# A change to a kernel

A Trainium2 kernel in raw Bass. Each change is traced through the code before it is run; then its result is given, and at the end why.

## The inputs

From the reference program:

~~~python
D_MODEL = 2048
BATCH = 1
SEQ = 256
DEPTH = 1
DEC_BATCH = 8
DEC_SEQ = 4
PAST_LEN = 1024
PAGE_SIZE = 128
ATTN_WIDTH = D_MODEL // 2
SSM_WIDTH = D_MODEL - ATTN_WIDTH
HEAD_DIM = 64
N_HEADS = ATTN_WIDTH // HEAD_DIM
N_KV_HEADS = 4
Q_PER_KV = N_HEADS // N_KV_HEADS
KV_WIDTH = N_KV_HEADS * HEAD_DIM
WINDOW = 128
BLOCK = 128
SSM_GROUP = 16
N_SSM_GROUPS = SSM_WIDTH // SSM_GROUP
STATE_DIM = 64
D_FF = 4 * D_MODEL
PROJ_WIDTH = ATTN_WIDTH + 2 * KV_WIDTH + SSM_WIDTH
EPS = 1e-6
NEG_INF = -1e30
DT_MIN = 1e-3
DT_MAX = 1e-1
kernel_name = 'hymba_swa_sink_s5_step'
_drawn_inputs = setup_inputs
def setup_inputs(seed: int = 0) -> dict:
    key = jax.random.key(seed)
    ks = jax.random.split(key, 32)
    f32 = jnp.float32
    nrm = lambda k, shape, s: jax.random.normal(k, shape, f32) * s
    gain = lambda k, shape: 1.0 + 0.05 * jax.random.normal(k, shape, f32)
    L = DEPTH
    G, P, H = N_SSM_GROUPS, STATE_DIM, SSM_GROUP
    a_im_base = math.pi * jnp.arange(P, dtype=f32)
    return {
        'x_prompt': nrm(ks[0], (BATCH, SEQ, D_MODEL), 1.0),
        'x_sample': nrm(ks[1], (DEC_BATCH, DEC_SEQ, D_MODEL), 1.0),
        'cache_k': nrm(ks[2], (L, DEC_BATCH, WINDOW, N_KV_HEADS, HEAD_DIM), 1.0),
        'cache_v': nrm(ks[3], (L, DEC_BATCH, WINDOW, N_KV_HEADS, HEAD_DIM), 1.0),
        'state_ssm_re': nrm(ks[4], (L, DEC_BATCH, G, P), 0.3),
        'state_ssm_im': nrm(ks[5], (L, DEC_BATCH, G, P), 0.3),
        'attn_norm_g': gain(ks[6], (L, D_MODEL)),
        'w_in': nrm(ks[7], (L, D_MODEL, PROJ_WIDTH), D_MODEL ** -0.5),
        'q_norm_g': gain(ks[8], (L, HEAD_DIM)),
        'k_norm_g': gain(ks[9], (L, HEAD_DIM)),
        'attn_sinks': nrm(ks[10], (L, N_HEADS), 1.0),
        'ssm_A_re': -0.5 + 0.01 * jax.random.normal(ks[11], (L, G, P), f32),
        'ssm_A_im': a_im_base + 0.01 * jax.random.normal(ks[12], (L, G, P), f32),
        'ssm_log_dt': jax.random.uniform(ks[13], (L, G), f32, math.log(DT_MIN), math.log(DT_MAX)),
        'ssm_B_re': nrm(ks[14], (L, G, P, H), (2 * H) ** -0.5),
        'ssm_B_im': nrm(ks[15], (L, G, P, H), (2 * H) ** -0.5),
        'ssm_C_re': nrm(ks[16], (L, G, H, P), (2 * P) ** -0.5),
        'ssm_C_im': nrm(ks[17], (L, G, H, P), (2 * P) ** -0.5),
        'ssm_D': nrm(ks[18], (L, SSM_WIDTH), 1.0),
        'w_glu': nrm(ks[19], (L, SSM_WIDTH, SSM_WIDTH), SSM_WIDTH ** -0.5),
        'b_glu': nrm(ks[20], (L, SSM_WIDTH), 0.01),
        'attn_out_g': gain(ks[21], (L, ATTN_WIDTH)),
        'ssm_out_g': gain(ks[22], (L, SSM_WIDTH)),
        'w_out': nrm(ks[23], (L, D_MODEL, D_MODEL), D_MODEL ** -0.5),
        'mlp_norm_g': gain(ks[24], (L, D_MODEL)),
        'w_mlp_up': nrm(ks[25], (L, D_MODEL, D_FF), D_MODEL ** -0.5),
        'w_mlp_down': nrm(ks[26], (L, D_FF, D_MODEL), D_FF ** -0.5),
    }
def setup_inputs(seed=0):
    import zlib
    import numpy as np
    out = dict(_drawn_inputs(seed))
    spreads = {}
    factors = {'q_norm_g': 2.949, 'ssm_A_re': 18.937, 'b_glu': 24.761}
    for name, (base, spread) in spreads.items():
        noise = np.random.default_rng([zlib.crc32(name.encode()), seed]).standard_normal(out[name].shape)
        drawn = base * np.exp(spread * noise) if base else spread * noise
        out[name] = __import__('jax').numpy.asarray(drawn.astype(out[name].dtype))
    for name, factor in factors.items():
        out[name] = (out[name] * factor).astype(out[name].dtype)
    return out
~~~

## The kernel

This version passes the check below. Parts that the changes do not touch are left out, as marked.

~~~python
from contextlib import ExitStack
import concourse.bass as bass
import numpy as np
from concourse import mybir
F32 = mybir.dt.float32
F32R = mybir.dt.float32r
ALU = mybir.AluOpType
ACT = mybir.ActivationFunctionType
AX = mybir.AxisListType
D_MODEL, SEQ, DEC_BATCH, DEC_SEQ = 2048, 256, 8, 4
ATTN_WIDTH = SSM_WIDTH = D_MODEL // 2
HEAD_DIM, N_KV_HEADS, Q_PER_KV, WINDOW = 64, 4, 4, 128
N_HEADS = N_KV_HEADS * Q_PER_KV
# ... lines 14 to 18 left out
P = 128
SAMPLE = DEC_BATCH * DEC_SEQ
TOK = SEQ + SAMPLE
KT = D_MODEL // P
# ... lines 23 to 25 left out
NCHUNK = SEQ // CHUNK
MASKED = -1e30
STEP_K, STEP_N = 2, 512
STEP_COLS = STEP_K * STEP_N
OUTS = STEP_N // P
SLOTS = 4
GROUP_STEPS = KT // STEP_K
HALF_STEPS = GROUP_STEPS // 2
S_U0, S_KV, S_U1, S_Q0, S_Q1 = 0, 8, 16, 24, 32
S_WA = 40
S_GLU = S_WA + 4 * HALF_STEPS
S_WS = S_GLU + 2 * HALF_STEPS
S_MLP = S_WS + 4 * HALF_STEPS
N_BLOCKS = 4
BLOCK_STEPS = 8 * GROUP_STEPS
# ... lines 41 to 53 stand in the diff
UNIT = {name: i for i, (name, _) in enumerate(UNITS)}
N_UNITS = len(UNITS)
STEPS_AT_END = {"g_u0": S_KV, "g_kv": S_U1, "g_u1": S_Q0, "g_q0": S_Q1, "g_q1": S_WA}
for _g in range(4):
    STEPS_AT_END[f"wa{_g}"] = S_WA + HALF_STEPS * (_g + 1)
    STEPS_AT_END[f"ws{_g}"] = S_WS + HALF_STEPS * (_g + 1)
    STEPS_AT_END[f"up{_g}"] = S_MLP + GROUP_STEPS * (_g + 1)
    if _g < 2:
        STEPS_AT_END[f"glu{_g}"] = S_GLU + HALF_STEPS * (_g + 1)
def steps_at_end(unit):
    if unit < N_UNITS:
        return STEPS_AT_END.get(UNITS[unit][0])
    return S_MLP + GROUP_STEPS * (4 + unit - N_UNITS + 1)
def small_units(unit):
    return sum(name not in STEPS_AT_END and name != "none" for name, _ in UNITS[:unit + 1])
def evacuations(unit):
    return sum(n for _, n in UNITS[unit % 2:unit + 1:2]) + len(
        range(N_UNITS + (unit - N_UNITS) % 2, unit + 1, 2))
SMALL = {}
def _small_columns():
    at = 0
    for name, width in (("g_in", KT), ("g_mlp", KT), ("g_attn", QT), ("g_ssm", QT), ("d_skip", QT),
                        ("b_glu", QT), ("g_q", 1), ("g_k", 1), ("sink_rows", 2),
                        ("sinks", N_HEADS), ("a_re", PAIRS), ("a_im", PAIRS), ("log_dt", PAIRS),
                        ("h0", 2 * PAIRS * DEC_BATCH), ("eps", 1)):
        SMALL[name] = slice(at, at + width)
        at += width
    return at
N_SMALL = _small_columns()
CONST = {"ident": slice(0, 128), "ones": slice(128, 256), "head_mean": slice(256, 384),
# ... lines 84 to 90 stand in the diff
    with ctx:
        place = [16512]
        def sb(name, cols, dt=F32, at=None):
            if at is None:
                at = place[0]
# ... lines 96 to 101 left out
        w_raw, _ = sb("w_raw", SLOTS * STEP_COLS)
        w_hi, _ = sb("w_hi", SLOTS * STEP_COLS, F32R)
        w_lo, _ = sb("w_lo", SLOTS * STEP_COLS, F32R)
        h_t, _ = sb("h_t", KT * TOK)
# ... lines 106 to 109 left out
        kv_t, _ = sb("kv_t", T4)
        v_tok, _ = sb("v_tok", 3 * KV_WIDTH)
        c_w, at_c = sb("c_w", 2 * PAIRS * 32)
        b_w, at_bw = sb("b_w", 2 * QT * P)
        powers, _ = sb("powers", 3 * PAIRS * CHUNK)
        t_1, at_t1 = sb("t_1", 2 * 16 * CHUNK)
        t_2, _ = sb("t_2", 2 * 16 * CHUNK)
        sq, at_sq = sb("sq", T4)
        au, _ = sb("au", T4)
        small, _ = sb("small", N_SMALL)
        const, _ = sb("const", N_CONST)
        r_b, _ = sb("r_b", TOK)
        ssq, _ = sb("ssq", TOK)
        stat, _ = sb("stat", 49)
        last_0, _ = sb("last_0", 2 * 16 * 9)
        x_g, _ = sb("x_g", KT * TOK, at=at_b)
        x_sq, _ = sb("x_sq", KT * TOK, at=at_b + 4 * KT * TOK)
        b_nat, _ = sb("b_nat", 2 * 1024, at=at_q)
        b_bar, _ = sb("b_bar", 2 * 1024, at=at_c)
        states, _ = sb("states", 2 * 16 * TOK, at=at_b)
        v_cache, _ = sb("v_cache", DEC_BATCH * KV_WIDTH, at=at_bw)
        a_hi_end = at_a + 4 * QT * 2 * TOK
        k_cache, _ = sb("k_cache", 2 * DEC_BATCH * WINDOW, at=at_a)
        s_samp, _ = sb("s_samp", 4 * 160, at=at_a + 8192)
        pt_samp, _ = sb("pt_samp", 512, at=at_a + 8192 + 2560)
        pt_new, _ = sb("pt_new", 512, at=at_a + 8192 + 2560 + 2048)
        at_bias = at_a + 8192 + 2560 + 2048 + 2048
        sample_bias, _ = sb("sample_bias", 4 * SAMPLE_KEYS, at=at_bias)
        samp_o, _ = sb("samp_o", 2 * P, at=at_bias + 2560)
        q_blk, _ = sb("q_blk", 2 * DEC_BATCH * 32, at=a_hi_end + 6144 + 6144)
        disc, _ = sb("disc", 14 * PAIRS, at=at_sq)
        ssq_part, _ = sb("ssq_part", TOK, at=at_t1)
        last_1, _ = sb("last_1", 2 * 16 * 9, at=at_bw)
        s_head, _ = sb("s_head", 4 * 384, at=a_hi_end)
        pt_head, _ = sb("pt_head", 2 * 4 * 384, at=a_hi_end + 6144)
        t_b, _ = sb("t_b", 2 * T4, at=at_q)
        s_relu, _ = sb("s_relu", 2 * T4, at=at_u)
        psum = ctx.enter_context(nc.psum_tensor("psum", [P, 8, 512], F32))
# ... lines 148 to 153 left out
        a4 = mov_a[:, :].rearrange("p (k h t) -> p k h t", h=2, t=TOK)
        b4 = mov_b[:, :].rearrange("p (k h t) -> p k h t", h=2, t=TOK)
# ... lines 156 to 168 left out
        sq3 = sq[:, :].rearrange("p (k t) -> p k t", t=TOK)
        au3 = au[:, :].rearrange("p (k t) -> p k t", t=TOK)
        st4 = states[:, :].rearrange("p (r j t) -> p r j t", r=2, t=TOK)
# ... lines 172 to 181 left out
        so3 = samp_o[:, :].rearrange("p (g c) -> p g c", g=2)
# ... lines 183 to 190 left out
        def gain(name, tiles, width=TOK):
            at = SMALL[name]
            return small[:, at.start + tiles.start:at.start + tiles.stop].unsqueeze(2) \
                .to_broadcast([P, tiles.stop - tiles.start, width])
        def over_tiles(ap, n):
            return ap.unsqueeze(1).to_broadcast([P, n, TOK])
        def banks(unit, n=OUTS, cols=TOK):
            b = 4 * (unit % 2)
            return psum[:, b:b + n, 0:cols]
# ... lines 200 to 212 left out
        psum_full = sem("psum_full")
        evacuated = [sem("evacuated_even"), sem("evacuated_odd")]
# ... lines 215 to 232 left out
        q_ready = sem("q_ready")
# ... lines 234 to 239 left out
        mix_raw = sem("mix_raw")
        mix_squared = sem("mix_squared")
        mix_gained = sem("mix_gained")
        mix_hi = sem("mix_hi")
        mix_lo = sem("mix_lo")
        mix_summed = sem("mix_summed")
# ... lines 246 to 258 left out
        last_copied = sem("last_copied")
        q_blk_zero = sem("q_blk_zero")
        block = ctx.enter_context(nc.Block())
        def unit_free(pe, unit, past=0):
            if unit >= 2:
                pe.wait_ge(evacuated[unit % 2], past * 4 + evacuations(unit - 2))
        def unit_full(eng, unit, past=0):
            steps = steps_at_end(unit)
            if steps is None:
                eng.wait_ge(psum_full, small_units(unit))
            else:
                eng.wait_ge(step_used, past * BLOCK_STEPS + steps)
        def unit_read(eng, unit, past=0):
            eng.wait_ge(evacuated[unit % 2], past * 4 + evacuations(unit))
        @block.sync
        def _(sp):
# ... lines 275 to 305 left out
            sp.dma_start(outs["vc"][:, :, :], ins["vc"][:, DEC_SEQ:WINDOW, :]).then_inc(stored, 16)
# ... lines 307 to 314 left out
            for half, kept in enumerate((last_0, last_1)):
                sp.wait_ge(last_copied, half + 1)
# ... lines 317 to 323 left out
        def _(act):
            def hi_part(n, past=0):
                act.wait_ge(raw_loaded[n % SLOTS], past * (16 * BLOCK_STEPS // SLOTS) + (n // SLOTS + 1) * 16)
                if n >= SLOTS:
                    act.wait_ge(step_used, past * BLOCK_STEPS + n - SLOTS + 1)
                nc.scalar.activation(hi3[:, n % SLOTS, :], raw3[:, n % SLOTS, :], ACT.Copy) \
                    .then_inc(hi_split, 1)
            def hi_parts(steps, past=0):
                for n in steps:
                    hi_part(n, past)
# ... lines 334 to 339 left out
            for k in range(4):
                act.wait_ge(x_gained, k + 1)
                nc.scalar.activation(a4[:, 4 * k:4 * k + 4, 0, :], xg3[:, 4 * k:4 * k + 4, :], ACT.Copy) \
                    .then_inc(x_hi, 1)
                hi_part(k)
            nc.scalar.activation(x_sq[:, :], h_t[:, :], ACT.Square).then_inc(x_squared, 1)
            def root(unit, mean):
                unit_full(act, unit)
                nc.scalar.activation(r_b[:, :], banks(unit, 1)[:, 0, :], ACT.Sqrt, bias=eps, scale=mean) \
                    .then_inc(evacuated[unit % 2], 1)
            hi_parts(range(4, 10))
            root(UNIT["rms_x"], 1.0 / D_MODEL)
            u = UNIT["b_turn"]
# ... lines 353 to 361 stand in the diff
                                         banks(u).rearrange("p (j r) t -> p j r t", r=2), ACT.Copy) \
# ... lines 363 to 372 stand in the diff
            act.wait_ge(c_loaded, 16)
            nc.scalar.mul(c4[:, 1, :, :], c4[:, 1, :, :], -1.0).then_inc(c_ready, 1)
            def head_scale(unit, dst, n):
                unit_full(act, unit)
                nc.scalar.activation(dst, banks(unit, n), ACT.Ln, bias=eps).then_inc(evacuated[unit % 2], 1)
            u = UNIT["kv_aux"]
            head_scale(u, sq3[:, 0:2, :], 2)
            b0 = 4 * (u % 2)
            nc.scalar.activation(v_tok[:, 0:512], psum[:, b0 + 2, 0:512], ACT.Copy).then_inc(evacuated[u % 2], 1)
            nc.scalar.activation(v_tok[0:SAMPLE, 512:768], psum[0:SAMPLE, b0 + 3, 0:256], ACT.Copy) \
                .then_inc(evacuated[u % 2], 1)
            unit_read(act, u)
            nc.scalar.activation(sq3[:, 0:2, :], sq3[:, 0:2, :], ACT.Exp, scale=-0.5).then_inc(rsqrt_ready, 1)
            hi_parts(range(28, 36))
            unit_read(act, UNIT["g_q0"])
            act.wait_ge(k_ready, 1)
            nc.scalar.activation(sq3, q3[:, 0:4, :], ACT.Square).then_inc(squared, 1)
            hi_parts(range(36, 40))
            head_scale(UNIT["qn0"], sq3, 4)
            unit_read(act, UNIT["qn0"])
            nc.scalar.activation(sq3, sq3, ACT.Exp, scale=-0.5).then_inc(rsqrt_ready, 1)
            hi_parts(range(40, 44))
            unit_read(act, UNIT["g_q1"])
            nc.scalar.activation(au3, q3[:, 4:8, :], ACT.Square).then_inc(squared, 1)
            head_scale(UNIT["qn1"], au3, 4)
            unit_read(act, UNIT["qn1"])
            nc.scalar.activation(au3, au3, ACT.Exp, scale=-0.5).then_inc(rsqrt_ready, 1)
            def exps(i):
# ... lines 401 to 407 left out
                for blk, cols in ((0, slice(0, 128)), (1, slice(128, 384))):
# ... lines 409 to 413 left out
            def soft_scale(n_softmax):
                act.wait_ge(sum_inverted, n_softmax + 1)
                if n_softmax == 1:
                    for b in range(4):
                        scaled = nc.scalar.activation(ss3[:, b, :], ss3[:, b, :], ACT.Copy,
                                                      scale=stat[:, 40 + b:41 + b])
                    scaled.then_inc(probs_ready, 1)
                    return
                for blk, cols in ((0, slice(0, 128)), (1, slice(128, 384))):
                    for b in range(4):
                        at = 16 + 4 * blk + b
                        scaled = nc.scalar.activation(sh3[:, b, cols], sh3[:, b, cols], ACT.Copy,
                                                      scale=stat[:, at:at + 1])
                scaled.then_inc(probs_ready, 1)
            def pt_out(i):
                u = UNIT[f"pt{i}"]
                unit_full(act, u)
                if i >= 2 and i % 2 == 0:
# ... lines 432 to 441 stand in the diff
                    act.wait_ge(last_copied, 2)
# ... lines 443 to 478 stand in the diff
            unit_read(act, UNIT["y0"])
            nc.scalar.activation(u3[:, 0:4, :], u3[:, 0:4, :], ACT.Gelu_apprx_tanh).then_inc(gelu_ready, 1)
            hi_parts(range(56, 60))
            unit_read(act, UNIT["y1"])
            nc.scalar.activation(u3[:, 4:8, :], u3[:, 4:8, :], ACT.Gelu_apprx_tanh).then_inc(gelu_ready, 1)
            for m in range(2):
                act.wait_ge(gelu_ready, m + 1)
                nc.scalar.activation(a4[:, 8 + 4 * m:12 + 4 * m, 0, :], u3[:, 4 * m:4 * m + 4, :], ACT.Copy) \
                    .then_inc(g_hi, 1)
            for m in range(2):
                hi_parts(range(60 + 4 * m, 64 + 4 * m))
                u = UNIT[f"glu{m}"]
                unit_full(act, u)
                if m == 0:
                    act.wait_ge(added, 4)
                for o in range(4):
                    at = SMALL["b_glu"].start + 4 * m + o
# ... lines 496 to 502 stand in the diff
                act.wait_ge(added, 4 + g + 1)
                act.wait_ge(h_summed, g) if g else act.wait_ge(mix_summed, 4)
                nc.scalar.activation(sq3, h3[:, 4 * g:4 * g + 4, :], ACT.Square).then_inc(h_squared, 1)
                act.wait_ge(h_gained, g + 1)
                nc.scalar.activation(a4[:, 4 * g:4 * g + 4, 0, :], au3, ACT.Copy).then_inc(h_hi, 1)
            for g in range(4):
                if g:
                    hi_parts(range(68 + 4 * g, 72 + 4 * g))
                h_parts(g)
            def mlp_hi(group, past=0, last=False):
                n = S_MLP + GROUP_STEPS * group + SLOTS
                hi_parts(range(n, n + GROUP_STEPS - (SLOTS if last else 0)), past)
            def relu_part(g, past=0, before=0):
                act.wait_ge(hid_ready, past * 4 + (before + g + 1))
                nc.scalar.activation(b4[:, 4 * g:4 * g + 4, 0, :], sr4[:, g % 2, :, :], ACT.Copy) \
# ... lines 518 to 532 left out
        def _(dve):
# ... lines 534 to 549 left out
            def tt(out, x, y, op):
                return nc.vector.tensor_tensor(out, x, y, op)
# ... lines 552 to 596 left out
            tt(ci, ci, inv, ALU.mult).then_inc(disc_ready, 1)
            def gain_x(k):
                dve.wait_ge(x_loaded[k], 16)
                tt(xg3[:, 4 * k:4 * k + 4, :], h3[:, 4 * k:4 * k + 4, :], gain("g_in", slice(4 * k, 4 * k + 4)),
                   ALU.mult).then_inc(x_gained, 1)
            def lo_x(k):
                dve.wait_ge(x_hi, k + 1)
                tt(a4[:, 4 * k:4 * k + 4, 1, :], xg3[:, 4 * k:4 * k + 4, :],
                   a4[:, 4 * k:4 * k + 4, 0, :].bitcast(F32), ALU.subtract).then_inc(x_lo, 1)
# ... lines 606 to 620 left out
            def project_out(name, dst):
                u = UNIT[name]
                unit_full(dve, u)
                tt(dst, banks(u), over_tiles(r_b[:, :], OUTS), ALU.mult).then_inc(evacuated[u % 2], 1)
            one_over_root(UNIT["rms_x"])
            project_out("g_u0", u3[:, 0:4, :])
            def multiply_add(dst, re, im, src, t1, t2, final=False):
                link(tt(t1, re, src, ALU.mult))
                link(tt(t2, im, src, ALU.mult))
                dve.wait_ge(dve_done, own[0] - 1)
                link(tt(dst, dst, t1, ALU.add))
                linked()
                if final:
                    tt(dst, dst, t2[:, ::-1, :, :], ALU.add).then_inc(scanned, 1)
                    return
                link(tt(dst, dst, t2[:, ::-1, :, :], ALU.add))
                linked()
            a3 = pw4[:, :, :, 0]
            def by_pair(j0, n):
                re = a3[:, 0, j0:j0 + 16].unsqueeze(1).unsqueeze(3).to_broadcast([P, 2, 16, n])
                im = a3[:, 1:3, j0:j0 + 16].unsqueeze(3).to_broadcast([P, 2, 16, n])
                return re, im
            prompt = st4[:, :, :, 0:SEQ].rearrange("p r j (c s) -> p r j c s", s=CHUNK)
            sample = st4[:, :, :, SEQ:TOK].rearrange("p r j (n i) -> p r j n i", i=DEC_SEQ)
            def scan_sample(half):
                re, im = by_pair(16 * half, DEC_BATCH)
                for i in range(DEC_SEQ):
                    src = h0v[:, :, 16 * half:16 * half + 16, :] if i == 0 else sample[:, :, :, :, i - 1]
                    multiply_add(sample[:, :, :, :, i], re, im, src, t1v[:, :, :, 0:DEC_BATCH],
                                 t2v[:, :, :, 0:DEC_BATCH])
            def scan_inside(half, steps):
                re, im = by_pair(16 * half, NCHUNK)
                for s in steps:
                    multiply_add(prompt[:, :, :, :, s], re, im, prompt[:, :, :, :, s - 1], t1v, t2v)
            def scan_across(half, chunks):
                js = slice(16 * half, 16 * half + 16)
                re = pw4[:, 0, js, :].unsqueeze(1).to_broadcast([P, 2, 16, CHUNK])
                im = pw4[:, 1:3, js, :]
# ... lines 659 to 681 stand in the diff
                dve.wait_ge(rsqrt_ready, 2 + m)
                nc.vector.scalar_tensor_tensor(q3[:, 4 * m:4 * m + 4, :], q3[:, 4 * m:4 * m + 4, :],
                                               stat[:, 48:49], buf, ALU.mult, ALU.mult).then_inc(q_ready, 1)
            dve.wait_ge(q_blk_zero, 1)
            dve.wait_ge(q_ready, 2)
            for half in range(2):
                rows = slice(64 * half, 64 * half + 64)
                for g in range(2):
                    src = q3[rows, 4 * g:4 * g + 4, SEQ:TOK].rearrange("p r (n i) -> p n r i", i=DEC_SEQ)
                    dst = qb4[rows, g, :, 16 * half:16 * half + 16].rearrange("p n (r i) -> p n r i", i=DEC_SEQ)
                    copied = nc.vector.tensor_copy(dst, src)
            copied.then_inc(qblk_ready, 1)
            def y_out(half):
                u = UNIT[f"y{half}"]
                unit_full(dve, u)
                for o in range(4):
                    q = 4 * half + o
                    at = SMALL["d_skip"].start + q
                    done = nc.vector.scalar_tensor_tensor(u3[:, q, :], u3[:, q, :], small[:, at:at + 1],
                                                          banks(u)[:, o, :], ALU.mult, ALU.add)
                done.then_inc(evacuated[u % 2], 1)
            delta = const[:, CONST["delta"]]
            def soft_max(i):
                u = UNIT[f"sc{i}"]
                unit_full(dve, u)
                for b in range(4):
                    t, half = 2 * i + b // 2, b % 2
                    head = (2 * (t // 4) + half) * Q_PER_KV + t % 4
                    biased = nc.vector.scalar_tensor_tensor(sh3[:, b, :], delta, SLOPES[head],
                                                            banks(u, 4, 384)[:, b, :], ALU.mult, ALU.add)
                biased.then_inc(evacuated[u % 2], 1)
                unit_read(dve, u)
                link(nc.vector.tensor_reduce(stat[:, 0:4], sh3[:, :, 0:128], AX.X, ALU.max))
                link(nc.vector.tensor_reduce(stat[:, 4:8], sh3[:, :, 128:384], AX.X, ALU.max))
                linked()
                m = stat[:, 0:8].rearrange("p (k b) -> p k b", k=2)
                at = SMALL["sinks"].start + 4 * i
                sink = small[:, at:at + 4].unsqueeze(1).to_broadcast([P, 2, 4])
                link(tt(m, m, sink, ALU.max))
                linked()
                link(nc.vector.tensor_scalar(stat[:, 8:16], stat[:, 0:8], -1.0, None, ALU.mult))
                linked()
                tt(stat[:, 24:32].rearrange("p (k b) -> p k b", k=2), sink,
                   stat[:, 8:16].rearrange("p (k b) -> p k b", k=2), ALU.add).then_inc(max_ready, 1)
            def invert_sum(n_softmax):
                dve.wait_ge(exp_ready, n_softmax)
                link(tt(stat[:, 16:24], stat[:, 16:24], stat[:, 24:32], ALU.add))
                linked()
                nc.vector.reciprocal(stat[:, 16:24], stat[:, 16:24]).then_inc(sum_inverted, 1)
            def sample_max():
                u = UNIT["ssc"]
                unit_full(dve, u)
                dve.wait_ge(bias_loaded, 16)
                bias = sample_bias[:, :].rearrange("p (b s) -> p b s", b=4)
                tt(ss3, banks(u, 4, SAMPLE_KEYS), bias, ALU.add).then_inc(evacuated[u % 2], 1)
                unit_read(dve, u)
                link(nc.vector.tensor_reduce(stat[:, 32:36], ss3, AX.X, ALU.max))
                linked()
                sink = small[:, SMALL["sink_rows"]].unsqueeze(2).to_broadcast([P, 2, 2])
# ... lines 741 to 743 left out
                link(nc.vector.tensor_scalar(stat[:, 36:40], stat[:, 32:36], -1.0, None, ALU.mult))
                linked()
                tt(stat[:, 44:48].rearrange("p (g b) -> p g b", g=2), sink,
                   stat[:, 36:40].rearrange("p (g b) -> p g b", g=2), ALU.add).then_inc(max_ready, 1)
            def invert_sample_sum():
                dve.wait_ge(exp_ready, 2)
# ... lines 750 to 758 stand in the diff
                else:
                    link(nc.vector.tensor_reduce(ssq_part[:, :], sq3.rearrange("p k t -> p t k"), AX.X, ALU.add))
                    linked()
                    tt(ssq[:, :], ssq[:, :], ssq_part[:, :], ALU.add).then_inc(mix_summed, 1)
                    dve.wait_ge(mix_summed, m + 1)
            def mix_lo_part(m, dst, hi):
                dve.wait_ge(mix_hi, m + 1)
                dve.wait_ge(mix_gained, m + 1)
                tt(dst, au3, hi.bitcast(F32), ALU.subtract).then_inc(mix_lo, 1)
            def attention_out(g):
                u = UNIT[f"pv{g}"]
# ... lines 770 to 781 stand in the diff
                for k in range(done[0], min(done[0] + n, 2 * (CHUNK - 1))):
                    if k < CHUNK - 1:
                        scan_inside(1, [k + 1])
                    else:
                        scan_across(1, [k - CHUNK + 2])
                done[0] += n
            soft_max(0)
            sample_max()
# ... lines 790 to 805 stand in the diff
            scan_more(2)
            def scale_out(name, m):
                u = UNIT[name]
                unit_full(dve, u)
                if m >= 2:
                    dve.wait_ge(added, m - 1)
                tt(tb4[:, m % 2, :, :], banks(u), over_tiles(r_b[:, :], OUTS), ALU.mult) \
                    .then_inc(evacuated[u % 2], 1)
            one_over_root(UNIT["rms_a"])
            scale_out("wa0", 0)
            scan_more(4)
            scale_out("wa1", 1)
            scan_more(4)
            scale_out("wa2", 2)
            scan_more(4)
            scale_out("wa3", 3)
            scan_more(30)
            lo_parts(range(56, 60))
            y_out(1)
            for m in range(2):
                dve.wait_ge(g_hi, m + 1)
                tt(a4[:, 8 + 4 * m:12 + 4 * m, 1, :], u3[:, 4 * m:4 * m + 4, :],
                   a4[:, 8 + 4 * m:12 + 4 * m, 0, :].bitcast(F32), ALU.subtract).then_inc(g_lo, 1)
            for m in range(2):
                lo_parts(range(60 + 4 * m, 64 + 4 * m))
# ... lines 831 to 837 stand in the diff
            def residual_out(g):
                scale_out(f"ws{g}", 4 + g)
                dve.wait_ge(added, 4 + g + 1)
                if g == 0:
# ... lines 842 to 844 left out
                tt(au3, h3[:, 4 * g:4 * g + 4, :], gain("g_mlp", slice(4 * g, 4 * g + 4)), ALU.mult) \
                    .then_inc(h_gained, 1)
                dve.wait_ge(h_squared, g + 1)
                if g == 0:
                    unit_full(dve, UNIT["rms_s"])
                    nc.vector.tensor_reduce(ssq[:, :], sq3.rearrange("p k t -> p t k"), AX.X, ALU.add) \
                        .then_inc(h_summed, 1)
                else:
                    link(nc.vector.tensor_reduce(ssq_part[:, :], sq3.rearrange("p k t -> p t k"), AX.X, ALU.add))
# ... lines 854 to 856 left out
                tt(a4[:, 4 * g:4 * g + 4, 1, :], au3, a4[:, 4 * g:4 * g + 4, 0, :].bitcast(F32), ALU.subtract) \
# ... lines 858 to 862 left out
            def mlp_lo(group, past=0, last=False):
                n = S_MLP + GROUP_STEPS * group + SLOTS
                lo_parts(range(n, n + GROUP_STEPS - (SLOTS if last else 0)), past)
            def up_out(unit, g, past=0, split_before=0):
                unit_full(dve, unit, past)
                if g >= 2:
                    dve.wait_ge(hid_lo, past * 4 + (split_before + g - 1))
                nc.vector.tensor_scalar(sr4[:, g % 2, :, :], banks(unit), 0.0, None, ALU.max) \
                    .then_inc(evacuated[unit % 2], 1)
# ... lines 872 to 874 left out
            def down_out(g, past=0):
# ... lines 876 to 878 left out
                tt(tb4[:, g % 2, :, :], banks(unit), over_tiles(r_b[:, :], OUTS), ALU.mult) \
                    .then_inc(evacuated[unit % 2], 1)
# ... lines 881 to 898 left out
        def _(pool):
# ... lines 900 to 905 left out
            def tt(out, x, y, op):
                return nc.gpsimd.tensor_tensor(out, x, y, op)
# ... lines 908 to 948 left out
            def copy_last(half):
# ... lines 950 to 954 left out
                copied.then_inc(last_copied, 1)
# ... lines 956 to 986 left out
        def _(pe):
            def mm(out, lhs_t, rhs, start=True, stop=True):
                return nc.tensor.matmul(out, lhs_t, rhs, start=start, stop=stop)
            def gemm(unit, first_step, n_steps, mov, tile0, past=0, past_units=0, ready=None, part=None):
                part = part or range(n_steps)
                if part.start == 0:
                    unit_free(pe, unit, past_units)
                for i in part:
                    n = first_step + i
                    pe.wait_ge(lo_split[n % SLOTS], past * (BLOCK_STEPS // SLOTS) + (n // SLOTS + 1))
                    for kk in range(STEP_K):
                        k = STEP_K * i + kk
                        if ready:
                            ready(k)
                        for o in range(OUTS):
                            out = banks(unit)[:, o, :]
                            w_h = hi4[:, n % SLOTS, kk, o * P:(o + 1) * P]
                            w_l = lo4[:, n % SLOTS, kk, o * P:(o + 1) * P]
                            x_h, x_l = mov[:, tile0 + k, 0, :], mov[:, tile0 + k, 1, :]
                            mm(out, w_h, x_h, start=k == 0, stop=False)
                            mm(out, w_h, x_l, start=False, stop=False)
                            last_mm = mm(out, w_l, x_h, start=False, stop=k == n_steps * STEP_K - 1)
                    last_mm.then_inc(step_used, 1)
            def parts_ready(signal, before=0):
                def ready(k):
                    if k % 4 == 0:
                        pe.wait_ge(signal, before + k // 4 + 1)
                return ready
            def sum_over_features(unit, signal, count):
# ... lines 1016 to 1025 stand in the diff
                        j = 16 * half + 2 * k + jj
                        rows = slice(32 * (j % 4), 32 * (j % 4) + 32)
                        for r in range(2):
                            done = mm(banks(u)[:, 2 * jj + r, :], bw4[rows, r, j // 4, :], u3[rows, j // 4, :])
                    done.then_inc(psum_full, 1)
            def project_states(half):
# ... lines 1032 to 1035 left out
                for o in range(4):
                    for jj in range(4):
                        j = 16 * half + 4 * o + jj
                        out = psum[32 * jj:32 * jj + 32, 4 * (u % 2) + o, 0:TOK]
                        for r in range(2):
                            done = mm(out, c4[:, r, j, :], st4[:, r, j % 16, :], start=r == 0, stop=r == 1)
                done.then_inc(psum_full, 1)
            def head_means(name, squares, n):
                u = UNIT[name]
                unit_free(pe, u)
                for k in range(n):
                    done = mm(banks(u)[:, k, :], head_mean, squares[:, k, :])
                return done
            def scores(i):
                u = UNIT[f"sc{i}"]
                unit_free(pe, u)
                for b in range(4):
                    t, rows = 2 * i + b // 2, slice(64 * (b % 2), 64 * (b % 2) + 64)
                    out = banks(u, 4, 384)[:, b, :]
# ... lines 1055 to 1057 left out
            def turn_probs(i, n_softmax):
# ... lines 1059 to 1061 left out
                for b in range(4):
                    for k in range(3):
                        cols = slice(128 * k, 128 * k + 128)
                        done = nc.tensor.transpose(banks(u, 4, 384)[:, b, cols], sh3[:, b, cols], ident)
                done.then_inc(psum_full, 1)
            def attend(g):
                u = UNIT[f"pv{g}"]
                unit_free(pe, u)
                unit_read(pe, UNIT[f"pt{2 * g}"])
                unit_read(pe, UNIT[f"pt{2 * g + 1}"])
                for r in range(4):
                    for half in range(2):
                        rows = slice(64 * half, 64 * half + 64)
                        cols = slice(64 * (2 * g + half), 64 * (2 * g + half) + 64)
                        probs = pt4[:, r // 2, 2 * (r % 2) + half, :]
                        out = psum[rows, 4 * (u % 2) + r, 0:SEQ]
# ... lines 1078 to 1081 left out
            gemm(UNIT["g_u0"], S_U0, GROUP_STEPS, a4, 0, ready=parts_ready(x_lo), part=range(6))
            pe.wait_ge(const_loaded, 16)
            sum_over_features(UNIT["rms_x"], x_summed, 1)
            u = UNIT["b_turn"]
            unit_free(pe, u)
            pe.wait_ge(bbar_ready, 1)
            for r in range(2):
                for q in range(QT):
                    turned = nc.tensor.transpose(
                        banks(u, 4, 512)[:, 2 * r + q // 4, (q % 4) * P:(q % 4 + 1) * P],
# ... lines 1092 to 1102 stand in the diff
            b0 = 4 * (UNIT["kv_aux"] % 2)
            for g in range(2):
                for t in range(2):
                    nc.tensor.transpose(psum[:, b0 + 2, t * KV_WIDTH + g * P:t * KV_WIDTH + (g + 1) * P],
                                        kv3[:, 2 + g, t * P:(t + 1) * P], ident)
                turned = nc.tensor.transpose(psum[0:SAMPLE, b0 + 3, g * P:(g + 1) * P],
                                             kv3[:, 2 + g, SEQ:TOK], ident)
            turned.then_inc(psum_full, 1)
            gemm(UNIT["g_q0"], S_Q0, GROUP_STEPS, a4, 0)
            gemm(UNIT["g_q1"], S_Q1, GROUP_STEPS, a4, 0, part=range(4))
            pe.wait_ge(squared, 2)
            head_means("qn0", sq3, 4).then_inc(psum_full, 1)
            gemm(UNIT["g_q1"], S_Q1, GROUP_STEPS, a4, 0, part=range(4, GROUP_STEPS))
            pe.wait_ge(squared, 3)
            head_means("qn1", au3, 4).then_inc(psum_full, 1)
            pe.wait_ge(k_ready, 1)
            pe.wait_ge(q_ready, 1)
            scores(0)
            u = UNIT["ssc"]
            unit_free(pe, u)
            pe.wait_ge(qblk_ready, 1)
            pe.wait_ge(kc_loaded, 16)
            for g in range(2):
                for n in range(DEC_BATCH):
                    out = psum[32 * (n % 4):32 * (n % 4) + 32, 4 * (u % 2) + 2 * g + n // 4, :]
                    mm(out[:, 0:WINDOW], qb4[:, g, n, :], kc4[:, g, n, :])
# ... lines 1129 to 1138 stand in the diff
            for b in range(4):
                nc.tensor.transpose(psum[:, 4 * (u % 2), b * P:(b + 1) * P], ss3[:, b, 0:WINDOW], ident)
                turned = nc.tensor.transpose(psum[0:SAMPLE, 4 * (u % 2) + 1, b * P:(b + 1) * P],
# ... lines 1142 to 1151 stand in the diff
            unit_read(pe, UNIT["spt"])
            pe.wait_ge(vc_loaded, 16)
            for g in range(2):
                for half in range(2):
                    cols = slice(64 * (2 * g + half), 64 * (2 * g + half) + 64)
                    out = psum[64 * half:64 * half + 64, 4 * (u % 2) + g, 0:P]
                    mm(out, v3[0:SAMPLE, 2, cols], ptn[0:SAMPLE, g, :, half, :], stop=False)
                    for n in range(DEC_BATCH):
                        done = mm(out[:, 16 * n:16 * n + 16], vc3[:, n, cols], pts[:, g, n, half, :],
                                  start=False, stop=n == DEC_BATCH - 1)
# ... lines 1162 to 1166 left out
            gemm(UNIT["wa0"], S_WA, HALF_STEPS, a4, 0, ready=parts_ready(mix_lo))
            sum_over_features(UNIT["rms_a"], mix_summed, 2)
            for g in range(1, 4):
                gemm(UNIT[f"wa{g}"], S_WA + HALF_STEPS * g, HALF_STEPS, a4, 0)
            project_states(1)
            gemm(UNIT["glu0"], S_GLU, HALF_STEPS, a4, QT, ready=parts_ready(g_lo))
            gemm(UNIT["glu1"], S_GLU + HALF_STEPS, HALF_STEPS, a4, QT)
            gemm(UNIT["ws0"], S_WS, HALF_STEPS, b4, 0, ready=parts_ready(mix_lo, 2))
            sum_over_features(UNIT["rms_s"], mix_summed, 4)
            for g in range(1, 4):
                gemm(UNIT[f"ws{g}"], S_WS + HALF_STEPS * g, HALF_STEPS, b4, 0)
            for g in range(2):
                gemm(UNIT[f"up{g}"], S_MLP + GROUP_STEPS * g, GROUP_STEPS, a4, 0,
# ... lines 1180 to 1238 left out
    put("g_attn", _tiles(x["attn_out_g"][0][head_order], QT))
    put("g_ssm", _tiles(x["ssm_out_g"][0], QT))
# ... lines 1241 to 1276 left out
    before = np.where(j >= i, -(i + P - j), MASKED)
# ... lines 1278 to 1281 left out
    for n4, half, r, i, g, nb in np.ndindex(4, 2, Q_PER_KV, DEC_SEQ, 2, 2):
# ... lines 1283 to 1312 left out
~~~

## The check

Each version is built for the chip and then run in the instruction-level simulator with its race detector on. The run must end, and the outputs must be finite and agree with the reference within bounds. A version can fail by a data race, a semaphore race, a deadlock, NaN or inf, wrong values, a read of memory that it has not written, or a refusal by the build. The simulator fills memory that was never written with NaN and refuses most reads of bytes that still belong to an earlier tile.

## Change 1, to the kernel above

~~~diff
--- before.py
+++ after.py
@@ -41,13 +41,13 @@
 N_STEPS = S_MLP + N_BLOCKS * BLOCK_STEPS
 POOL_SPLITS = range(12, S_WA + 16)
 UNITS = (
-    [("g_u0", 1), ("rms_x", 1), ("none", 0), ("b_turn", 1), ("g_kv", 1), ("bu0_0", 1)]
-    + [x for k in range(1, 8) for x in (("none", 0), (f"bu0_{k}", 1))]
-    + [("g_u1", 1), ("kv_aux", 3), ("g_q0", 1), ("g_q1", 1), ("qn0", 1), ("qn1", 1),
-       ("sc0", 1), ("ssc", 1), ("y0", 1), ("bu1_0", 1), ("bu1_1", 1), ("pt0", 1), ("sc1", 1),
-       ("bu1_2", 1), ("bu1_3", 1), ("spt", 2), ("pt1", 1), ("bu1_4", 1), ("bu1_5", 1),
-       ("sc2", 1), ("bu1_6", 1), ("bu1_7", 1), ("pv0", 1), ("spv", 1), ("pt2", 1), ("sc3", 1), ("pt3", 1),
-       ("pv1", 1), ("wa0", 1), ("rms_a", 1), ("wa1", 1), ("wa2", 1), ("wa3", 1), ("y1", 1),
+    [("g_u0", 1), ("rms_x", 1), ("none", 0), ("b_turn", 1)]
+    + [(f"bu0_{k}", 1) for k in range(8)]
+    + [("g_kv", 1), ("g_u1", 1), ("kv_aux", 3), ("g_q0", 1), ("none", 0), ("g_q1", 1), ("qn0", 1),
+       ("qn1", 1), ("sc0", 1), ("ssc", 1), ("y0", 1)]
+    + [(f"bu1_{k}", 1) for k in range(8)]
+    + [("pt0", 1), ("sc1", 1), ("spt", 2), ("pt1", 1), ("sc2", 1), ("pv0", 2), ("spv", 1), ("pt2", 1),
+       ("sc3", 1), ("pt3", 1), ("none", 0), ("pv1", 2), ("wa0", 1), ("rms_a", 1), ("wa1", 1), ("wa2", 1), ("wa3", 1), ("y1", 1),
        ("glu0", 1), ("glu1", 1), ("ws0", 1), ("rms_s", 1), ("ws1", 1), ("ws2", 1), ("ws3", 1),
        ("up0", 1), ("up1", 1), ("rms_h", 1), ("up2", 1), ("up3", 1)]
 )
@@ -84,7 +84,7 @@
          "delta": slice(384, 768)}
 N_CONST = 768
 SAMPLE_KEYS = WINDOW + SAMPLE
-ACROSS_BEFORE_Q1 = 11
+ACROSS_BEFORE_Q1 = 16
 SLOPES = [2.0 ** (-8.0 * (h + 1) / N_HEADS) for h in range(N_HEADS)]
 def build_program(nc, ins, outs):
     ctx = ExitStack()
@@ -353,9 +353,9 @@
             unit_full(act, u)
             nc.scalar.activation(b_w[:, :].rearrange("p (b n) -> p b n", b=4), banks(u, 4, 512), ACT.Copy) \
                 .then_inc(evacuated[u % 2], 1)
-            hi_parts(range(10, 14))
-            def bu_out(half, ks):
-                for k in ks:
+            hi_parts(range(10, 12))
+            def bu_out(half):
+                for k in range(0, 8, 2):
                     u = UNIT[f"bu{half}_{k}"]
                     unit_full(act, u)
                     nc.scalar.activation(st4[:, :, 2 * k:2 * k + 2, :].rearrange("p r j t -> p j r t"),
@@ -363,10 +363,8 @@
                         .then_inc(evacuated[u % 2], 1)
             act.wait_ge(powers_ready, 1)
             act.wait_ge(x_summed, 1)
-            for k in range(6):
-                bu_out(0, [k])
-                hi_part(14 + k)
-            bu_out(0, [6, 7])
+            bu_out(0)
+            hi_parts(range(12, 20))
             unit_read(act, UNIT["g_kv"])
             nc.scalar.activation(sq3[:, 0:2, :], kv3[:, 0:2, :], ACT.Square).then_inc(squared, 1)
             hi_parts(range(20, 28))
@@ -432,10 +430,21 @@
                     unit_full(act, UNIT["pv0"])
                 nc.scalar.activation(pt4[:, i % 2, :, :], banks(u, 4, 384), ACT.Copy) \
                     .then_inc(evacuated[u % 2], 1)
-            def mix_parts(m, dst):
-                act.wait_ge(mix_raw, m + 1)
-                if m:
-                    act.wait_ge(mix_summed, m)
+            def attention_squares(g):
+                u = UNIT[f"pv{g}"]
+                unit_full(act, u)
+                act.wait_ge(mix_summed, g) if g else act.wait_ge(q_ready, 1)
+                nc.scalar.activation(sq3[:, :, 0:SEQ], banks(u, 4, SEQ), ACT.Square).then_inc(evacuated[u % 2], 1)
+                unit_read(act, UNIT["spv"])
+                nc.scalar.activation(sq3[:, :, SEQ:TOK].rearrange("p r (n i) -> p r n i", i=DEC_SEQ),
+                                     so3[:, g, :].rearrange("p (n r i) -> p r n i", r=Q_PER_KV, i=DEC_SEQ),
+                                     ACT.Square).then_inc(mix_squared, 1)
+            def attention_hi(g):
+                act.wait_ge(mix_gained, g + 1)
+                nc.scalar.activation(a4[:, 4 * g:4 * g + 4, 0, :], au3, ACT.Copy).then_inc(mix_hi, 1)
+            def ssm_parts(m, dst):
+                act.wait_ge(mix_raw, m - 1)
+                act.wait_ge(mix_summed, m)
                 nc.scalar.activation(sq3, au3, ACT.Square).then_inc(mix_squared, 1)
                 act.wait_ge(mix_gained, m + 1)
                 if m == 2:
@@ -443,36 +452,35 @@
                 nc.scalar.activation(dst, au3, ACT.Copy).then_inc(mix_hi, 1)
             exps(0)
             exps(1)
+            unit_full(act, UNIT["y0"])
+            act.wait_ge(last_copied, 1)
+            bu_out(1)
             soft_scale(0)
             soft_scale(1)
-            unit_full(act, UNIT["y0"])
-            act.wait_ge(last_copied, 1)
-            bu_out(1, range(0, 2))
             pt_out(0)
             exps(2)
-            bu_out(1, range(2, 4))
-            soft_scale(2)
             u = UNIT["spt"]
             unit_full(act, u)
             b0 = 4 * (u % 2)
             nc.scalar.activation(pt_samp[:, :], psum[:, b0, 0:512], ACT.Copy).then_inc(evacuated[u % 2], 1)
             nc.scalar.activation(pt_new[0:SAMPLE, :], psum[0:SAMPLE, b0 + 1, 0:512], ACT.Copy) \
                 .then_inc(evacuated[u % 2], 1)
+            soft_scale(2)
             pt_out(1)
-            bu_out(1, range(4, 6))
             exps(3)
-            bu_out(1, range(6, 8))
-            soft_scale(3)
             u = UNIT["spv"]
             unit_full(act, u)
             nc.scalar.activation(so3, psum[:, 4 * (u % 2):4 * (u % 2) + 2, 0:P], ACT.Copy) \
                 .then_inc(evacuated[u % 2], 1)
-            mix_parts(0, a4[:, 0:4, 0, :])
+            attention_squares(0)
+            soft_scale(3)
+            attention_hi(0)
             pt_out(2)
             exps(4)
             soft_scale(4)
             pt_out(3)
-            mix_parts(1, a4[:, 4:8, 0, :])
+            attention_squares(1)
+            attention_hi(1)
             hi_parts(range(44, 48))
             root(UNIT["rms_a"], 1.0 / ATTN_WIDTH)
             hi_parts(range(48, 56))
@@ -496,7 +504,7 @@
                     gate = nc.scalar.activation(tb4[:, m, o, :], banks(u)[:, o, :], ACT.Sigmoid,
                                                 bias=small[:, at:at + 1])
                 gate.then_inc(evacuated[u % 2], 1)
-                mix_parts(2 + m, b4[:, 4 * m:4 * m + 4, 0, :])
+                ssm_parts(2 + m, b4[:, 4 * m:4 * m + 4, 0, :])
             hi_parts(range(68, 72))
             root(UNIT["rms_s"], 1.0 / SSM_WIDTH)
             def h_parts(g):
@@ -659,23 +667,32 @@
                 for c in chunks:
                     carry = prompt[:, :, :, c - 1, CHUNK - 1].unsqueeze(3).to_broadcast([P, 2, 16, CHUNK])
                     multiply_add(prompt[:, :, :, c, :], re, im, carry, t1v, t2v, final=c == NCHUNK - 1)
+            def bu_out(half):
+                for k in range(1, 8, 2):
+                    u = UNIT[f"bu{half}_{k}"]
+                    unit_full(dve, u)
+                    nc.vector.tensor_copy(st4[:, :, 2 * k:2 * k + 2, :].rearrange("p r j t -> p j r t"),
+                                          banks(u).rearrange("p (j r) t -> p j r t", r=2)) \
+                        .then_inc(evacuated[u % 2], 1)
             def states_there(half):
                 unit_read(dve, UNIT[f"bu{half}_6"])
                 unit_read(dve, UNIT[f"bu{half}_7"])
             dve.wait_ge(powers_ready, 1)
+            bu_out(0)
             states_there(0)
+            scan_sample(0)
+            scan_inside(0, range(1, 6))
             project_out("g_kv", kv3)
-            scan_sample(0)
-            scan_inside(0, range(1, 10))
+            scan_inside(0, range(6, 14))
             project_out("g_u1", u3[:, 4:8, :])
             dve.wait_ge(rsqrt_ready, 1)
             nc.vector.scalar_tensor_tensor(kv3[:, 0:2, :], kv3[:, 0:2, :], small[:, SMALL["g_k"]],
                                            sq3[:, 0:2, :], ALU.mult, ALU.mult).then_inc(k_ready, 1)
             link(nc.vector.tensor_scalar(stat[:, 48:49], small[:, SMALL["g_q"]], HEAD_DIM ** -0.5, None, ALU.mult))
-            scan_inside(0, range(10, 16))
-            scan_across(0, range(1, 4))
+            scan_inside(0, range(14, 16))
+            scan_across(0, range(1, 8))
             project_out("g_q0", q3[:, 0:4, :])
-            scan_across(0, range(4, ACROSS_BEFORE_Q1))
+            scan_across(0, range(8, ACROSS_BEFORE_Q1))
             project_out("g_q1", q3[:, 4:8, :])
             scan_across(0, range(ACROSS_BEFORE_Q1, CHUNK))
             for m, buf in ((0, sq3), (1, au3)):
@@ -750,9 +767,8 @@
                 link(tt(stat[:, 40:44], stat[:, 40:44], stat[:, 44:48], ALU.add))
                 linked()
                 nc.vector.reciprocal(stat[:, 40:44], stat[:, 40:44]).then_inc(sum_inverted, 1)
-            def mix_gain(m, name):
+            def mix_sum(m):
                 dve.wait_ge(mix_squared, m + 1)
-                tt(au3, au3, gain(name, slice(4 * (m % 2), 4 * (m % 2) + 4)), ALU.mult).then_inc(mix_gained, 1)
                 if m % 2 == 0:
                     nc.vector.tensor_reduce(ssq[:, :], sq3.rearrange("p k t -> p t k"), AX.X, ALU.add) \
                         .then_inc(mix_summed, 1)
@@ -770,12 +786,14 @@
                 if g:
                     dve.wait_ge(mix_lo, g)
                 unit_full(dve, u)
-                nc.vector.tensor_copy(au3[:, :, 0:SEQ], banks(u, 4, SEQ)).then_inc(evacuated[u % 2], 1)
+                tt(au3[:, :, 0:SEQ], banks(u, 4, SEQ), gain("g_attn", slice(4 * g, 4 * g + 4), SEQ), ALU.mult) \
+                    .then_inc(evacuated[u % 2], 1)
                 unit_read(dve, UNIT["spv"])
-                nc.vector.tensor_copy(au3[:, :, SEQ:TOK].rearrange("p r (n i) -> p r n i", i=DEC_SEQ),
-                                      so3[:, g, :].rearrange("p (n r i) -> p r n i", r=Q_PER_KV, i=DEC_SEQ)) \
-                    .then_inc(mix_raw, 1)
-                mix_gain(g, "g_attn")
+                tt(au3[:, :, SEQ:TOK].rearrange("p r (n i) -> p r n i", i=DEC_SEQ),
+                   so3[:, g, :].rearrange("p (n r i) -> p r n i", r=Q_PER_KV, i=DEC_SEQ),
+                   gain("g_attn", slice(4 * g, 4 * g + 4), DEC_BATCH).unsqueeze(3)
+                   .to_broadcast([P, Q_PER_KV, DEC_BATCH, DEC_SEQ]), ALU.mult).then_inc(mix_gained, 1)
+                mix_sum(g)
                 mix_lo_part(g, a4[:, 4 * g:4 * g + 4, 1, :], a4[:, 4 * g:4 * g + 4, 0, :])
             done = [0]
             def scan_more(n):
@@ -790,16 +808,22 @@
             y_out(0)
             invert_sum(1)
             invert_sample_sum()
-            soft_max(1)
-            invert_sum(3)
-            soft_max(2)
-            invert_sum(4)
+            dve.wait_ge(last_copied, 1)
+            bu_out(1)
             states_there(1)
             scan_sample(1)
+            soft_max(1)
+            scan_more(1)
+            invert_sum(3)
+            scan_more(4)
+            soft_max(2)
+            scan_more(1)
+            invert_sum(4)
+            scan_more(1)
             attention_out(0)
+            scan_more(2)
+            soft_max(3)
             scan_more(1)
-            soft_max(3)
-            scan_more(2)
             invert_sum(5)
             scan_more(4)
             attention_out(1)
@@ -831,7 +855,9 @@
                 unit_read(dve, UNIT[f"glu{m}"])
                 dve.wait_ge(mix_lo, 2 + m)
                 tt(au3, u3[:, 4 * m:4 * m + 4, :], tb4[:, m, :, :], ALU.mult).then_inc(mix_raw, 1)
-                mix_gain(2 + m, "g_ssm")
+                dve.wait_ge(mix_squared, 2 + m + 1)
+                tt(au3, au3, gain("g_ssm", slice(4 * m, 4 * m + 4)), ALU.mult).then_inc(mix_gained, 1)
+                mix_sum(2 + m)
                 mix_lo_part(2 + m, b4[:, 4 * m:4 * m + 4, 1, :], b4[:, 4 * m:4 * m + 4, 0, :])
             lo_parts(range(68, 72))
             one_over_root(UNIT["rms_s"])
@@ -1016,10 +1042,10 @@
                 unit_free(pe, unit)
                 pe.wait_ge(signal, count)
                 mm(banks(unit, 1)[:, 0, :], ones, ssq[:, :]).then_inc(psum_full, 1)
-            def project_pairs(half, ks):
+            def project_pairs(half):
                 unit_read(pe, UNIT["b_turn"])
                 unit_read(pe, UNIT[f"g_u{half}"])
-                for k in ks:
+                for k in range(8):
                     u = UNIT[f"bu{half}_{k}"]
                     unit_free(pe, u)
                     for jj in range(2):
@@ -1092,11 +1118,8 @@
                         bbar4[:, r, 4 * q:4 * q + 4, :].rearrange("p j c -> p (j c)"), ident)
             turned.then_inc(psum_full, 1)
             gemm(UNIT["g_u0"], S_U0, GROUP_STEPS, a4, 0, part=range(6, GROUP_STEPS))
-            gemm(UNIT["g_kv"], S_KV, GROUP_STEPS, a4, 0, part=range(2))
-            for k in range(6):
-                project_pairs(0, [k])
-                gemm(UNIT["g_kv"], S_KV, GROUP_STEPS, a4, 0, part=range(k + 2, k + 3))
-            project_pairs(0, [6, 7])
+            project_pairs(0)
+            gemm(UNIT["g_kv"], S_KV, GROUP_STEPS, a4, 0)
             gemm(UNIT["g_u1"], S_U1, GROUP_STEPS, a4, 0)
             pe.wait_ge(squared, 1)
             head_means("kv_aux", sq3, 2)
@@ -1129,10 +1152,9 @@
                     done = mm(out[:, WINDOW:WINDOW + SAMPLE], qb4[:, g, n, :], kv3[:, g, SEQ:TOK])
             done.then_inc(psum_full, 1)
             project_states(0)
-            project_pairs(1, range(0, 2))
+            project_pairs(1)
             turn_probs(0, 1)
             scores(1)
-            project_pairs(1, range(2, 4))
             u = UNIT["spt"]
             unit_free(pe, u)
             pe.wait_ge(probs_ready, 2)
@@ -1142,10 +1164,8 @@
                                              ss3[:, b, WINDOW:WINDOW + SAMPLE], ident)
             turned.then_inc(psum_full, 1)
             turn_probs(1, 3)
-            project_pairs(1, range(4, 6))
             pe.wait_ge(q_ready, 2)
             scores(2)
-            project_pairs(1, range(6, 8))
             attend(0)
             u = UNIT["spv"]
             unit_free(pe, u)
~~~

### Trace

1. Hunks in order.
   - UNITS is reordered: `bu*_k` become contiguous, "none" entries move, and `pv0`/`pv1` now count 2 evacuations.
   - `ACROSS_BEFORE_Q1` goes from 11 to 16.
   - ACT `bu_out` takes even k only, and hi steps 12..19 follow it.
   - ACT gains `attention_squares`, `attention_hi` and `ssm_parts`, and its middle sequence is reordered.
   - The DVE gains `bu_out` for odd k, and its scans are redistributed.
   - `mix_gain` becomes `mix_sum`, and `attention_out` multiplies straight from PSUM.
   - The DVE softmax and scan order changes, and the glu part applies its gain inline.
   - PE `project_pairs` runs all eight k at once, before `g_kv` and before `turn_probs(0, 1)`.

2. Unit numbers: b_turn 3, bu0_0..7 = 4..11, g_kv 12, g_u1 13, kv_aux 14, g_q0 15, none 16, g_q1 17, qn0 18, qn1 19, sc0 20, ssc 21, y0 22, bu1_0..7 = 23..30, pt0 31, sc1 32, spt 33, pt1 34, sc2 35, pv0 36, spv 37, pt2 38, sc3 39, pt3 40, none 41, pv1 42, wa0 43, rms_a 44. PE issues its small units in that order wherever its lines are printed, so the `small_units` thresholds match `psum_full`.

3. Can the two `bu_out` functions mix parity increments? In half 0, even k sits in units 4, 6, 8, 10 (ACT, banks 0-3) and odd k in 5, 7, 9, 11 (DVE, banks 4-7). In half 1, even k is odd-numbered (23, 25, 27, 29) and odd k even-numbered. Each parity has one evacuating engine, and unit u+2 is filled only after u is evacuated. `states_there` reads both counts, through k=6 and k=7. That closes.

4. Does the DVE overwrite `x_g` or `x_sq`, which alias `states`? PE consumed every `x_lo` in g_u0, and waited `x_summed` in rms_x, before filling bu0_1. `unit_full(dve, bu0_1)` therefore orders the write behind them. For half 1, `y_out(0)` waited for y0, and `dve.wait_ge(last_copied, 1)` covers the copy.

5. Does the weight pipeline stall?
   - hi 11 needs `step_used` 8, the end of g_u0, which PE reaches before the pairs.
   - hi 12 follows `bu_out(0)`, and PE does not need step 12 before the pairs.
   - hi 35 needs 32, the end of g_q0.
   - g_q1 (17) needs g_q0 (15) evacuated. The DVE does this after `scan_across(0, range(1, 8))`, which needs nothing from g_q1.
   - hi 36..39 need 33..36, given by `part=range(4)`.
   - Pool's order around `powers_ready` is left out.

6. Is the scan complete? Inside covers 1..5, 6..13, 14..15. Across covers 1..7 and 8..15, so the final step with c = 15 lies before g_q1, and the later range(16, 16) is empty. `scan_more` calls total 1+4+1+1+2+1+4 = 14, followed by 2, 4, 4, 4 and 30. The clamp at 30 finishes them.

7. Can the attention middle deadlock? bu1_0 needs ssc evacuated and bu1_1 needs y0 evacuated. Both evacuations precede `bu_out(1)` on the DVE. ACT does `bu_out(1)` before `soft_scale(0)`, whose `sum_inverted` 1 comes before the DVE's `bu_out(1)`. Then pt0 waits bu1_6 and sc1 waits bu1_7. `soft_scale(3)` wants `sum_inverted` 4, given by `invert_sum(4)` before `attention_out(0)`. `attention_hi(0)` wants `mix_gained` 1, which the DVE gives without needing `mix_squared`. pt2 waits both pv0 evacuations, and both precede what they feed. No cycle appears.

8. Are the buffers in `mov_a` safe? `samp_o` is at bytes 17408..18431 from `at_a`, inside tile 7's lo half (17280..18431). The next to write there after the spv copy is `mix_lo_part(1, ...)`, after `mix_squared` 2 and `mix_gained` 2, so both readers are done. Tiles 0..3 end at 9216 and touch `k_cache` and `s_samp`, whose PE reads ended before spt was full. ACT waited for that.

9. `sq3` and `au3`: `act.wait_ge(mix_summed, g) if g else act.wait_ge(q_ready, 1)` protects `sq3` from both earlier DVE reads. `au3` is rewritten for g=1 only after `mix_lo` 1, which follows `mix_hi` 1. In `ssm_parts`, m=2 waits `mix_raw` 1 and m=3 waits 2, which matches the two remaining increments. The broadcast gain has shape [P, 4, 8, 4], equal to the output view and within three free dimensions.

10. Who reads pv0's banks? ACT has `unit_full(act, u)` and then `nc.scalar.activation(sq3[:, :, 0:SEQ], banks(u, 4, SEQ), ACT.Square)`. The DVE has `unit_full(dve, u)` and then `tt(au3[:, :, 0:SEQ], banks(u, 4, SEQ), gain(...))`. For g=0, u=36: both read banks 0-3, all partitions, columns 0..255. For g=1, u=42: the same four banks again.

11. Does anything order these reads? For g=0, ACT holds `q_ready` 1 and its own spv copy. The DVE holds `unit_full`, and its `unit_read(spv)` comes after the PSUM read. `mix_squared` is awaited only in `mix_sum`, also after it. For g=1, ACT waits `mix_summed` 1 and the DVE waits `mix_lo` 1, both facts about g=0. Both engines may then leave on the same `psum_full` value. Each increments `evacuated[0]`, but neither waits for the other's increment. The old version had one reader: the DVE copied to `au3`, and ACT squared from SBUF after `mix_raw`.

12. Do two reads matter? The Trainium skill's PSUM page states that ScalarE and VectorE reads of one bank and quadrant at the same time raise `PSUM_COLLISION`, reads against reads included, and that colliding readers mostly get wrong data. Its remedy is a semaphore guard by bank and quadrant, absent here. The two increments cause no semaphore ambiguity, because every later even wait needs both or only a count reached before them.

13. Weighing: the counts, aliases and dependency chains close as far as printed. The open access is the unordered ACT/DVE pair on banks 0-3 for pv0 and again for pv1. The conflict does not need differing values, only the missing order. Whether the detector treats a read pair as a conflict is the remaining doubt. The forecast is a PSUM bank conflict between `attention_squares` and `attention_out`, first at pv0.

Verdict before the run: it fails with a data race (chance of passing: 42 in 100).

### Result

The version failed with a data race.

~~~text
PsumBankConflict: PSUM bank conflict (core 0): DVE READ(psum) and the earlier Activation READ(psum) both use PSUM bank 0, partitions 0-31, and nothing orders them: the earlier instruction is Activation instruction #132 and engine DVE is only synchronized with Activation instructions through #130.
Prior Instruction I-586 : ACT Activation wait:S[q_ready]>=1 out=[dt.float32@sq_64_set:[[1152, 128], [288, 4], [1, 256]]] in=[dt.float32@psum_set:[[4096, 128], [512, 4], [1, 256]], 0, 1, 0] func=ActivationFunctionType.Square  update:S[evacuated_even]++1
Current Instruction I-1896 : DVE TensorTensor wait:S[psum_full]>=30 out=[dt.float32@au_65_set:[[1152, 128], [288, 4], [1, 256]]] in=[dt.float32@psum_set:[[4096, 128], [512, 4], [1, 256]], dt.float32@small_66_set+32:[[693, 128], [1, 4], [0, 256]]] op=AluOpType.mult  update:S[evacuated_even]++1
~~~

## Trying a fix

Step 11 found it: Activation #132 is the pv0 `Square` in `attention_squares`, and the `TensorTensor` waiting `psum_full` >= 30 is the read in `attention_out`. Both use bank 0, partitions 0-31. The DVE must wait for ACT's `evacuated` increment, for pv0 and pv1.

~~~diff
--- before.py
+++ after.py
@@ -787,4 +787,5 @@
                     dve.wait_ge(mix_lo, g)
                 unit_full(dve, u)
+                dve.wait_ge(evacuated[u % 2], evacuations(u) - 1)
                 tt(au3[:, :, 0:SEQ], banks(u, 4, SEQ), gain("g_attn", slice(4 * g, 4 * g + 4), SEQ), ALU.mult) \
                     .then_inc(evacuated[u % 2], 1)
~~~

The threshold leaves out only the DVE's own increment, which comes after the wait, so ACT's read must be complete and the count is unambiguous. Before squaring, ACT needs only `q_ready` or `mix_summed` 1, the softmax work and the spv copy, all available before this wait, so no cycle should arise. The same line covers pv1. The remaining risk is a second fault in the reordered attention or in left-out lines that the early stop hid. Chance of passing: 85 in 100.

The patched version passed the check.

The run confirms that ordering the reads clears the conflict; the patched version was not run on a chip. It cures the fault and gives up the overlap of the two reads. The DVE's read now also comes after what ACT does before its `Square`, such as the spv copy at `pv0`. The same line serves `pv1`, not tested alone. "The DVE must wait" is too strong: ACT waiting for the DVE's read would also order the pair. "ACT needs only" leaves out its own `unit_full(act, u)`.

## Why change 1 failed

The rule that decides the case is in the message and in the Trainium skill's PSUM page: two engines may not access one bank and quadrant at once, reads included. Before the change the DVE alone read these banks, and ACT squared the copy in `au3` after `mix_raw`. A chip would be harmed whenever the reads overlap (not run).

The trace in hindsight. The forecast was right. Steps 10 and 11 decided it: they found two readers of banks 0-3 released by one `psum_full` value, with the DVE's waits for spv and `mix_squared` placed after its PSUM read. Step 12 supplied the read-against-read rule. The result settles the doubt in step 13: the checker does treat an unordered pair of reads as a bank conflict. The same gap at `pv1`, which the trace also named, is not in the message; the line added in the patched version covers it as well. Step 5 rested partly on Pool lines that are left out, as it said.

To carry over. When a change gives a PSUM bank and quadrant a second reader on another engine, check that a chain of waits puts one read after the completion of the other, in either order. A shared "full" semaphore orders each after the matmuls but not against each other, and on trn2 two reads of one bank and quadrant can collide.
